# Two transformer layers: differential and latent attention, squared-ReLU MLPs, final RMS norm

A Trainium2 kernel in Tile, and a series of changes to it. Each change is traced through the code, then its result is given.

The kernel keeps the residual `res` feature-major in SBUF and runs two layers, each an attention block followed by an MLP. Each fp32 operand of `mm3` is split into a high and a low F32R part, and `mm3` adds three matmuls into one PSUM bank. `Weights` streams weight units by DMA into four `raw` slots and splits them into three-deep `wh` and `wl` slots one unit ahead of use. The classes `Filler`, `Weave` and `Later` fix the order in which the code issues projections, attention steps and delayed vector work. Tile orders the engines by data dependence and gives out slots of shared tags, 46 of them for `big` and eight PSUM banks over `acc`, `s`, `tr` and `o`; in the prologue `Engines` also keeps program order.

## The inputs

The reference program's inputs, by name, type and shape:

~~~text
x: float32 [1, 512, 1024]
attn_norm_g: float32 [2, 1024]
w_qkv_a: float32 [1, 1024, 3072]
lambda_q1: float32 [1, 64]
lambda_k1: float32 [1, 64]
lambda_q2: float32 [1, 64]
lambda_k2: float32 [1, 64]
subln_g: float32 [1, 128]
w_o_a: float32 [1, 1024, 1024]
kv_in_norm_g: float32 [1024]
w_dkv: float32 [1024, 320]
kv_norm_g: float32 [256]
w_ukv: float32 [256, 2048]
w_dq: float32 [1, 1024, 384]
q_norm_g: float32 [1, 384]
w_uq: float32 [1, 384, 1536]
w_o_b: float32 [1, 1024, 1024]
mlp_norm_g: float32 [2, 1024]
w_up: float32 [2, 1024, 4096]
w_down: float32 [2, 4096, 1024]
final_norm_g: float32 [1024]
~~~

## The kernel

This version passes the check below.

~~~python
import math
from contextlib import ExitStack
import numpy as np
import concourse.bass as bass
import concourse.tile as tile
from concourse import mybir
from concourse._compat import with_exitstack
F32 = mybir.dt.float32
F32R = mybir.dt.float32r
AF = mybir.ActivationFunctionType
ALU = mybir.AluOpType
P = 128
T = 512
NT = T // P
D = 1024
KD = D // P
DFF = 4096
NH = 8
HD = 64
EPS = 1e-6
SUBLN_EPS = 1e-5
LAMBDA_INIT = 0.8 - 0.6 * math.exp(-0.3 * 0)
SCALE_A = HD ** -0.5
SCALE_B = (128 + 64) ** -0.5
MASKED = -1e30
G_ATTN_A, G_ATTN_B, G_MLP_A, G_MLP_B, G_KVIN, G_KV, G_Q, G_SUB = 0, 8, 16, 24, 32, 40, 42, 45
G_ROWS = 46
class Engines:
    class Ordered:
        def __init__(self, owner, engine):
            self.owner, self.engine = owner, engine
        def __getattr__(self, name):
            op = getattr(self.engine, name)
            if name == "dma_start" or not self.owner.kept:
                return op
            def call(*args, **kw):
                return self.owner.tc.keep_in_program_order(op(*args, **kw))
            return call
    def __init__(self, tc):
        self.tc, self.kept = tc, False
        self.sync = tc.nc.sync
        self.vector, self.scalar, self.tensor, self.gpsimd = (
            self.Ordered(self, e) for e in (tc.nc.vector, tc.nc.scalar, tc.nc.tensor, tc.nc.gpsimd))
class Weights:
    RAW, DEPTH = 4, 3
    def __init__(self, nc, pool, size):
        self.nc, self.pool, self.size = nc, pool, size
        self.specs, self.raws, self.parts = [], [], []
        self.taken = 0
        self.eng = nc.vector
    def add(self, name, shape, loads, cols=None, outs=None, eng=None):
        self.specs.append((name, shape, loads, cols, outs, eng or self.eng))
        return len(self.specs) - 1
    def tile(self, dt, name, tag, shape, bufs):
        n = shape[1] * shape[2]
        assert n <= self.size, (name, shape)
        t = self.pool.tile([P, self.size], dt, name=name, tag=tag, bufs=bufs)
        return t[:, :n].rearrange("p (a b) -> p a b", b=shape[2])
    def load(self, upto):
        while len(self.raws) < min(upto, len(self.specs)):
            name, shape, loads, *_ = self.specs[len(self.raws)]
            raw = self.tile(F32, name + "r", "raw", shape, self.RAW)
            for to, src in loads:
                self.nc.sync.dma_start(raw[to], src)
            self.raws.append(raw)
    def prep(self, upto):
        while len(self.parts) < min(upto, len(self.specs)):
            n = len(self.parts)
            self.load(n + 1)
            name, shape, _, cols, outs, eng = self.specs[n]
            to = (P, shape[1], cols or shape[2])
            h = self.tile(F32R, name + "h", "wh", to, self.DEPTH)
            l = self.tile(F32R, name + "l", "wl", to, self.DEPTH)
            raw = self.raws[n]
            for d, v in outs or [(lambda t: t, lambda t: t)]:
                self.nc.scalar.copy(d(h), v(raw))
                eng.tensor_sub(d(l), v(raw), d(h).bitcast(F32))
            self.parts.append((h, l))
            self.raws[n] = None
            self.load(n + 1 + self.RAW)
    def get(self, n):
        assert n == self.taken, (n, self.taken, self.specs[n][0])
        self.taken += 1
        self.prep(n + 1)
        got, self.parts[n] = self.parts[n], None
        return got
    def ahead(self):
        self.prep(self.taken + 1)
class Filler:
    def __init__(self, jobs):
        self.gen = self.chain(jobs)
        self.left = sum(c for c, _ in jobs)
        self.debt = 0.0
    @staticmethod
    def chain(jobs):
        for _, job in jobs:
            yield from job()
    def pull(self, us):
        self.debt += us
        while self.debt > 0:
            c = next(self.gen, None)
            if c is None:
                self.left = self.debt = 0.0
                return
            self.debt -= c
            self.left -= c
    def drain(self):
        self.pull(1e9)
class Later:
    def __init__(self):
        self.now, self.count, self.due = 0.0, 0, []
    def add(self, us, fn):
        self.count += 1
        self.due.append((self.now + us, self.count, fn))
        self.due.sort(key=lambda d: d[:2])
    def spent(self, us):
        self.now += us
        while self.due and self.due[0][0] <= self.now:
            self.due.pop(0)[2]()
    def flush(self):
        while self.due:
            self.due.pop(0)[2]()
class Weave:
    def __init__(self):
        self.active = []
    def tick(self, share, fill):
        n = max(1, len(self.active))
        for t in list(self.active):
            if next(t, StopIteration) is StopIteration:
                self.active.remove(t)
            else:
                fill.pull(share / n)
        if not self.active:
            fill.pull(share)
    def run(self, tasks, per, fill, settle=0):
        ticks = len(tasks) * per
        n = 0
        while n < ticks or settle and self.active:
            if n % per == 0 and n < ticks:
                self.active.insert(0, tasks[n // per])
            self.tick(fill.left / max(1, ticks + settle - n), fill)
            n += 1
        fill.drain()
def side(jobs, task, every):
    fill = Filler(jobs)
    while next(task, StopIteration) is not StopIteration:
        fill.pull(every)
    fill.drain()
ALL = slice(None)
UNIT = 1152
PASS = 0.000422
SPACE = 0.7
ROPE_US = 6.5
WARM = 14
PER, LAG_P, LAG_T, LAG_O = 2, 1, 2, 2
LAG_N = (1, 1, 3, 1)
SETTLE_A, SETTLE_B = 8, 4
OP_TAGS = ("acc", "s", "acc", "s", "acc")
@with_exitstack
def trunk(ctx: ExitStack, tc: tile.TileContext, io: dict, out: bass.AP):
    nc = Engines(tc)
    PSUM = bass.MemoryType.PSUM
    const = ctx.enter_context(tc.tile_pool(name="const", bufs=1))
    wp = ctx.enter_context(tc.tile_pool(name="wp", bufs=1))
    ap = ctx.enter_context(tc.tile_pool(name="ap", bufs=1))
    ps = ctx.enter_context(tc.tile_pool(name="ps", bufs=1, space=PSUM))
    NBIG = 46
    BANKS = {"acc": 3, "s": 2, "tr": 2, "o": 1}
    def big(name, dt=F32):
        return ap.tile([P, T], dt, name=name, tag="big", bufs=NBIG)
    def small(name, n=8):
        return ap.tile([P, n], F32, name=name, tag="small", bufs=48)
    def bank(name, tag):
        return ps.tile([P, T], F32, name=name, tag=tag, bufs=BANKS[tag])
    def xs_set(name):
        t = [[ap.tile([P, 4, T], F32R, name=f"{name}{n}{m}", tag="xs", bufs=4) for m in "hl"] for n in range(2)]
        return t, [tuple(t[c // 4][m][:, c % 4, :] for m in range(2)) for c in range(KD)]
    W = Weights(nc, wp, UNIT)
    later = Later()
    def w_view(w, c0, n, k0, nk):
        return w.rearrange("(k p) m -> p k m", p=P)[:, k0:k0 + nk, c0:c0 + n]
    def w_unit(w, c0, n, k0, nk, name, **kw):
        return W.add(name, (P, nk, n), [((ALL,), w_view(w, c0, n, k0, nk))], **kw)
    def w_units(w, c0, n, name, k0=0, nk=KD, step=4):
        return [(w_unit(w, c0, n, k, min(step, k0 + nk - k), f"{name}_{k}"), k - k0, min(step, k0 + nk - k))
                for k in range(k0, k0 + nk, step)]
    def rsqrt_cols(dst, ms, eps, scale=None):
        n = ms.shape[1]
        e = small("rs_e", n)
        if scale is None:
            nc.vector.tensor_scalar_add(e, ms, eps)
        else:
            nc.vector.tensor_scalar(e, ms, scale, eps, op0=ALU.mult, op1=ALU.add)
        nc.gpsimd.tensor_tensor(dst, e, mhalf.to_broadcast([P, n]), op=ALU.pow)
    def transposes(dst, src_of, n=NT):
        for i in range(n):
            nc.tensor.transpose(dst[:, i * P:(i + 1) * P], src_of(i), ident)
    def row_wide(cols, name):
        wide = big(name + "_w")
        nc.vector.tensor_copy(wide.rearrange("p (i q) -> p i q", q=P),
                              cols.unsqueeze(2).to_broadcast([P, NT, P]))
        return wide
    def row_ps(wide, name):
        dst = bank(name + "_ps", "tr")
        transposes(dst, lambda i: wide[:, i * P:(i + 1) * P])
        return dst
    def split_into(h, l, src, scale=None):
        if scale is None:
            nc.scalar.copy(h, src)
            nc.vector.tensor_sub(l, src, h.bitcast(F32))
        else:
            nc.scalar.activation(h, src, AF.Copy, scale=scale)
            nc.vector.scalar_tensor_tensor(l, src, scale, h.bitcast(F32), op0=ALU.mult, op1=ALU.subtract)
    def split(src, name, scale=None):
        h, l = big(name + "h", F32R), big(name + "l", F32R)
        split_into(h, l, src, scale)
        return h, l
    def mm3(dst, a, b, start, stop):
        (ah, al), (bh, bl) = a, b
        nc.tensor.matmul(dst, ah, bh, start=start, stop=False)
        nc.tensor.matmul(dst, ah, bl, start=False, stop=False)
        nc.tensor.matmul(dst, al, bh, start=False, stop=stop)
        us = 3 * PASS * max(256, dst.shape[-1])
        later.spent(us)
        return us
    def sub(pair, *idx):
        return tuple(t[idx] for t in pair)
    def square_sum(src, accum, first):
        if first:
            nc.scalar.activation(accum, src, AF.Square)
        else:
            sq = big("sq")
            nc.scalar.activation(sq, src, AF.Square)
            nc.gpsimd.tensor_add(accum, accum, sq)
    def col_sums(src, dst, name):
        pair = split(src, name)
        yield
        d = bank(name + "ps", "tr")
        for i in range(NT):
            cols = slice(i * P, (i + 1) * P)
            nc.tensor.matmul(d[:, 2 * i:2 * i + 2], pair[0][:, cols], ones, start=True, stop=False)
            nc.tensor.matmul(d[:, 2 * i:2 * i + 2], pair[1][:, cols], ones, start=False, stop=True)
        nc.vector.tensor_copy(dst, d[:, 0:2 * NT:2])
    def project(units, xs, name, done, n_m=2):
        nk = sum(n for _, _, n in units)
        def job():
            dsts = [bank(f"{name}_{m}", "acc") for m in range(n_m)]
            for u, k0, n in units:
                w = W.get(u)
                for m in range(n_m):
                    for k in range(n):
                        yield mm3(dsts[m], sub(w, ALL, k, slice(m * P, (m + 1) * P)), xs[k0 + k],
                                  k0 + k == 0, k0 + k == nk - 1)
                        if m == k == 0:
                            W.ahead()
                    if k0 + n == nk:
                        done(m, dsts[m])
        return nk * n_m * 3 * PASS * T, job
    def values(units, wsel, xs, nk, rcol, got, name):
        def job(ws=None):
            if ws is None:
                ws = [(W.get(u), k0, n) for u, k0, n in units]
            for pr in range(2):
                vh, vl = big(f"{name}vh{pr}", F32R), big(f"{name}vl{pr}", F32R)
                dst = bank(f"{name}vps{pr}", "acc")
                for ii in range(2):
                    tok = slice((2 * pr + ii) * P, (2 * pr + ii + 1) * P)
                    for w, k0, n in ws:
                        for k in range(n):
                            yield mm3(dst[:, ii * 256:(ii + 1) * 256], sub(xs[k0 + k], ALL, tok),
                                      wsel(w, k), k0 + k == 0, k0 + k == nk - 1)
                for ii in range(2):
                    def part(ii=ii, dst=dst, vh=vh, vl=vl, pr=pr):
                        cols = slice(ii * 256, (ii + 1) * 256)
                        split_into(vh[:, cols], vl[:, cols], dst[:, cols], rcol[:, 2 * pr + ii:2 * pr + ii + 1])
                    later.add(ii * SPACE, part)
                got.append((vh, vl))
            W.ahead()
        return nk * NT * 3 * PASS * 256, job
    def v_of(got):
        return lambda hh: lambda j: sub(got[j // 2], ALL, slice((j % 2) * 256 + hh * P, (j % 2) * 256 + (hh + 1) * P))
    def out_proj(w, heads, h0, n, finish, name, tags=("acc",)):
        step = 2
        units = [w_unit(w, m * P, step * P, h0, n, f"{name}w{h0}{m}") for m in range(0, KD, step)]
        def job():
            for at, u in enumerate(units):
                wu = W.get(u)
                for m in range(step):
                    c = step * at + m
                    dst = bank(f"{name}{h0}{c}", tags[c % len(tags)])
                    for k in range(n):
                        yield mm3(dst, sub(wu, ALL, k, slice(m * P, (m + 1) * P)), heads[h0 + k], k == 0, k == n - 1)
                        if m == k == 0:
                            W.ahead()
                    nc.vector.tensor_add(res[:, c, :], dst, res[:, c, :])
                    if finish is not None:
                        finish(c)
        return n * KD * 3 * PASS * T, job
    HALVES = (slice(0, HD), slice(HD, P))
    def stack_q(t, name):
        got = []
        for c in range(2):
            own, other = HALVES[c], HALVES[1 - c]
            s = big(f"{name}s{c}", F32R)
            nc.scalar.copy(s[own, :], t[own, :])
            nc.vector.tensor_sub(s[other, :], t[own, :], s[own, :].bitcast(F32))
            got.append(s)
        return got
    def stack_k(t, name):
        rest = big(f"{name}l", F32R)
        got = []
        for c in range(2):
            own, other = HALVES[c], HALVES[1 - c]
            s = big(f"{name}d{c}", F32R)
            nc.scalar.copy(s[own, :], t[own, :])
            nc.vector.tensor_sub(rest[own, :], t[own, :], s[own, :].bitcast(F32))
            nc.vector.tensor_copy(s[other, :], s[own, :])
            got.append(s)
        return got, rest
    def mm2(dst, q, k, rest, c, tok, n, start):
        own = HALVES[c]
        nc.tensor.matmul(dst, q[:, tok], k[:, :n], start=start, stop=False)
        nc.tensor.matmul(dst, q[own, tok], rest[own, :n], start=False, stop=True)
        later.spent(2 * PASS * max(256, n))
    def rope(src, tabs, got, name, parts=split):
        cosr, sinr = tabs
        t, sw = big(name + "t"), big(name + "sw")
        def swap(b):
            o = (b ^ 1) * 32
            nc.scalar.copy(sw[b * 32:(b + 1) * 32, :], src[o:o + 32, :])
        def turn():
            nc.gpsimd.tensor_mul(sw, sw, sinr)
            nc.gpsimd.tensor_add(t, t, sw)
        for b in range(4):
            later.add(b * SPACE, lambda b=b: swap(b))
        later.add(SPACE, lambda: nc.vector.tensor_mul(t, src, cosr))
        later.add(4 * SPACE, turn)
        later.add(ROPE_US, lambda: got.append(parts(t, name)))
    def tables(rb, name):
        cosr, sinr = big(name + "c"), big(name + "s")
        nc.vector.tensor_mul(cosr, cos0, rb)
        nc.vector.tensor_mul(sinr, sin0, rb)
        return cosr, sinr
    def wait(ticks):
        for _ in range(ticks):
            yield
    def softmax_parts(s, i, scale, total, name):
        n = P * (i + 1)
        st = small(name + "st", 1)
        sm = big(name + "sm")
        nc.vector.tensor_tensor_reduce(
            sm[:, :n], s[:, :n], mask[:, T - n:], -scale, 3e38, ALU.add, ALU.min, st)
        nc.scalar.activation(sm[:, :n], sm[:, :n], AF.Exp, bias=st, scale=-1.0, accum_out=total)
        return sm
    class Head:
        def __init__(self, name, at, quarter, hh):
            self.name, self.at, self.quarter, self.hh = name, at, quarter, hh
            self.o = self.a = None
    def attend(hd, a, i):
        name, gq, ii = hd.name, i // 2, i % 2
        if ii == 0:
            hd.a = [ap.tile([P, 4, 2 * P], F32R, name=f"{name}at{n}{gq}", tag=f"at{n}", bufs=2) for n in "hl"]
        ath, atl = hd.a
        tr = bank(f"{name}tr{i}", "tr")
        transposes(tr, lambda j: a[:, j * P:(j + 1) * P], i + 1)
        cols = (ALL, slice(0, i + 1), slice(ii * P, (ii + 1) * P))
        src = tr[:, :(i + 1) * P].rearrange("p (j q) -> p j q", q=P)
        nc.scalar.copy(ath[cols], src)
        nc.vector.tensor_sub(atl[cols], src, ath[cols].bitcast(F32))
        if ii == 0:
            return
        yield from wait(LAG_O)
        if gq == 0:
            hd.o = bank(name + "o", "o")
        vs = hd.quarter.vs(hd.hh)
        for j in range(i + 1):
            lo = P if j == i else 0
            mm3(hd.o[:, gq * 2 * P + lo:(gq + 1) * 2 * P], vs(j), (ath[:, j, lo:], atl[:, j, lo:]), j == 0, j == i)
    def task_a(hd, i, heads):
        name, n, tok = hd.name, P * (i + 1), slice(i * P, (i + 1) * P)
        q, k = hd.quarter.qs[hd.hh], hd.quarter.ks[hd.hh]
        tot = small(name + "tot", 2)
        got = []
        for c in range(2):
            s = bank(f"{name}s{i}{c}", "s")
            mm2(s[:, :n], q[c], k[0][c], k[1], c, tok, n, True)
            got.append(softmax_parts(s, i, SCALE_A, tot[:, c:c + 1], f"{name}{i}{c}"))
        yield from wait(LAG_P)
        p0, p1 = got
        rc = small(name + "rc", 2)
        nc.vector.reciprocal(rc, tot)
        nc.vector.tensor_scalar(p1[:, :n], p1[:, :n], rc[:, 1:2], nlam, op0=ALU.mult, op1=ALU.mult)
        nc.vector.scalar_tensor_tensor(p0[:, :n], p0[:, :n], rc[:, 0:1], p1[:, :n], op0=ALU.mult, op1=ALU.add)
        yield from wait(LAG_T)
        yield from attend(hd, p0, i)
        if i < NT - 1:
            return
        yield from wait(LAG_N[0])
        osb = big(name + "osb")
        nc.scalar.copy(osb, hd.o)
        yield from wait(LAG_N[1])
        otok = bank(name + "otok", "tr")
        transposes(otok, lambda j: osb[:, j * P:(j + 1) * P])
        ss, r = small(name + "ss", 4), small(name + "r", 4)
        junk = big(name + "junk")
        for j in range(NT):
            cols = slice(j * P, (j + 1) * P)
            nc.scalar.activation(junk[:, cols], otok[:, cols], AF.Square, accum_out=ss[:, j:j + 1])
        rsqrt_cols(r, ss, SUBLN_EPS, 1.0 / P)
        yield from wait(LAG_N[2])
        wide = row_wide(r, name + "rb")
        yield from wait(LAG_N[3])
        rbo = row_ps(wide, name + "rb")
        nc.vector.scalar_tensor_tensor(osb, osb, gsub, rbo, op0=ALU.mult, op1=ALU.mult)
        heads[hd.at] = split(osb, name + "on")
    def task_b(hd, i, heads):
        name, n, tok = hd.name, P * (i + 1), slice(i * P, (i + 1) * P)
        qt = hd.quarter
        s = bank(f"{name}s{i}", "s")
        mm3(s[:, :n], sub(qt.qs[hd.hh], ALL, tok), sub(qt.ks[hd.hh], ALL, slice(0, n)), True, False)
        mm2(s[:, :n], qt.qr[0][hd.hh], *krs[0], hd.hh, tok, n, False)
        tot, rcp = small(name + "tot", 1), small(name + "rc", 1)
        p = softmax_parts(s, i, SCALE_B, tot, f"{name}{i}")
        yield from wait(LAG_P)
        nc.vector.reciprocal(rcp, tot)
        nc.vector.tensor_scalar_mul(p[:, :n], p[:, :n], rcp)
        yield from wait(LAG_T)
        yield from attend(hd, p, i)
        if i == NT - 1:
            yield from wait(LAG_N[0])
            heads[hd.at] = split(hd.o, name + "on")
    w_qkv = io["w_qkv_a"].rearrange("o d m -> (o d) m")
    w_oa = io["w_o_a"].rearrange("o d m -> (o d) m")
    w_dkv, w_ukv = io["w_dkv"], io["w_ukv"]
    w_dq = io["w_dq"].rearrange("o d m -> (o d) m")
    w_uq = io["w_uq"].rearrange("o d m -> (o d) m")
    w_ob = io["w_o_b"].rearrange("o d m -> (o d) m")
    class Quarter:
        def __init__(self):
            self.qs, self.ks, self.v = [], [], []
            self.vs = v_of(self.v)
            self.qr = []
    xs_a, xs_m0, xs_q, xs_kv, xs_m1 = [], [], [], [], []
    rt, heads_a, heads_b = [], [None] * NH, [None] * NH
    r0 = small("r0", 4)
    def qkv_jobs(qt, v_first):
        q = Quarter()
        def v_job():
            return values(w_units(w_qkv, 2 * D + 256 * qt, 256, f"wv{qt}"), lambda w, k: sub(w, ALL, k),
                          xs_a, KD, r0, q.v, f"va{qt}")
        jobs = [v_job()] if v_first else []
        if v_first:
            for u in range(2):
                W.specs[u] = W.specs[u][:-1] + (nc.gpsimd if u == 1 else nc.vector,)
        for at, nm, got, parts in ((0, "q", q.qs, stack_q), (D, "k", q.ks, stack_k)):
            jobs.append(project(w_units(w_qkv, at + 256 * qt, 256, f"w{nm}{qt}"), xs_a, f"{nm}{qt}",
                                lambda m, dst, nm=nm, got=got, parts=parts: rope(dst, rt, got, f"{nm}{qt}{m}", parts)))
        if not v_first:
            jobs.append(v_job())
        return q, jobs
    def split_for(xm, gi, ssq):
        def finish(c):
            split_into(*xm[c], res[:, c, :], g(gi + c))
            square_sum(res[:, c, :], ssq[0], c == 0)
        return finish
    ssq_m0, ssq_b, ssq_m1 = [], [], []
    W.eng = nc.gpsimd
    quarters_a, fill_a = [], []
    q, first_a = qkv_jobs(0, True)
    quarters_a.append(q)
    for qt in range(3):
        q, js = qkv_jobs(qt + 1, False)
        quarters_a.append(q)
        fill_a.append(js)
    fill_a.append([out_proj(w_oa, heads_a, 0, 4, None, "oa")])
    W.eng = nc.vector
    last_a = [out_proj(w_oa, heads_a, 4, 4, split_for(xs_m0, G_MLP_A, ssq_m0), "oa", OP_TAGS)]
    r2b = []
    def hidden(w_up, xs, half, hid, name):
        def done(m, dst):
            a = big(name + "a")
            nc.scalar.activation(a, dst, AF.Relu)
            nc.vector.tensor_mul(a, dst, a)
            hid.append(split(a, name + "h"))
        return [project(w_units(w_up, half * 2048 + mp * 256, 256, f"{name}u{half}{mp}"), xs, f"{name}u{half}{mp}", done)
                for mp in range(8)]
    def down_features(w_dn, hid, half, finish, name):
        def done(mp, m, dst):
            c = 2 * mp + m
            t = big(name + "t")
            nc.vector.tensor_mul(t, dst, r2b[0])
            (nc.gpsimd if half == 0 else nc.vector).tensor_add(res[:, c, :], res[:, c, :], t)
            if finish is not None:
                finish(c)
        return [project(w_units(w_dn, mp * 256, 256, f"{name}d{half}{mp}", k0=16 * half, nk=16), hid, f"{name}d{half}{mp}",
                        lambda m, dst, mp=mp: done(mp, m, dst)) for mp in range(4)]
    def finish_b(c):
        split_into(*xs_q[c], res[:, c, :], g(G_ATTN_B + c))
        xs_kv.append(split(res[:, c, :], f"xkv{c}", g(G_KVIN + c)))
        square_sum(res[:, c, :], ssq_b[0], c == 0)
    hid0 = [[], []]
    up0, down0 = [None, None], [None, None]
    for half in range(2):
        up0[half] = hidden(io["w_up"][0], xs_m0, half, hid0[half], "m0")
        down0[half] = down_features(io["w_down"][0], hid0[half], half, finish_b if half else None, "m0")
    us, cs = [], []
    ssq_u, ssq_c = [], []
    krs, kr_raw, tkq = [], [], {}
    def u_done(m, dst):
        us.append(split(dst, f"u{m}", g(G_Q + m)))
        square_sum(dst, ssq_u[0], m == 0)
    def c_done(m, dst):
        cs.append(split(dst, f"c{m}", g(G_KV + m)))
        square_sum(dst, ssq_c[0], m == 0)
    dq = project(w_units(w_dq, 0, 384, "wdq", step=3), xs_q, "dq", u_done, n_m=3)
    dkv = project(w_units(w_dkv, 0, 256, "wdkv"), xs_kv, "dkv", c_done)
    twice = [(lambda t, b=b: t[:, :, b * HD:(b + 1) * HD], lambda t: t) for b in range(2)]
    kr_u = w_unit(w_dkv, 256, HD, 0, KD, "wkr", cols=P, outs=twice)
    krj = project([(kr_u, 0, KD)], xs_kv, "kr", lambda m, dst: rope(dst, tkq["k"], krs, "kr"), n_m=1)
    def kvq_jobs(qt):
        q = Quarter()
        def pairs(w, k, at):
            return sub(w, ALL, k, slice(at, at + P))
        def heads_mul(kind, units, sel, xin, nk, got, nm):
            def job():
                w = W.get(units)
                for hh in range(2):
                    dst = bank(f"{nm}{qt}{hh}", "acc")
                    for k in range(nk):
                        yield mm3(dst, pairs(w, k, sel(hh)), xin[k], k == 0, k == nk - 1)
                    if hh == 0:
                        W.ahead()
                    t = big(nm + "t")
                    nc.vector.tensor_mul(t, dst, tkq[kind])
                    got.append(split(t, f"{nm}{qt}{hh}"))
                if kind == "rq":
                    dst = bank(f"qr{qt}", "acc")
                    for k in range(nk):
                        yield mm3(dst, pairs(w, k, 2 * P), xin[k], k == 0, k == nk - 1)
                    rope(dst, tkq["q"], q.qr, f"qr{qt}", stack_q)
                else:
                    w4 = tuple(t.rearrange("p k (h m) -> p k h m", h=2) for t in w)
                    _, v = values(None, lambda w, k: sub(w, ALL, k, ALL, slice(P, 2 * P)), xin, nk, tkq["rc"], q.v, f"vb{qt}")
                    yield from v([(w4, 0, nk)])
            return (2 * nk + (nk if kind == "rq" else nk * 2)) * 3 * PASS * T, job
        outs = [
            (lambda t: t[:, :, 0:2 * P].rearrange("p k (h m) -> p k h m", h=2),
             lambda t: t.rearrange("p k (h m) -> p k h m", h=2)[:, :, :, 0:P]),
            (lambda t: t[:, :, 2 * P:3 * P].rearrange("p k (h m) -> p k h m", h=2),
             lambda t: t.rearrange("p k (h m) -> p k h m", h=2)[:, :, :, P:P + HD]),
        ]
        uq = w_unit(w_uq, 384 * qt, 384, 0, 3, f"wuq{qt}", outs=outs)
        ukv = w_unit(w_ukv, 512 * qt, 512, 0, 2, f"wukv{qt}")
        return q, [heads_mul("rq", uq, lambda hh: hh * P, us, 3, q.qs, "qn"),
                   heads_mul("rc_b", ukv, lambda hh: hh * 2 * P, cs, 2, q.ks, "kn")]
    W.eng = nc.gpsimd
    quarters_b, fill_b = [], []
    q, first_b = kvq_jobs(0)
    quarters_b.append(q)
    for qt in range(3):
        q, js = kvq_jobs(qt + 1)
        quarters_b.append(q)
        fill_b.append(js)
    fill_b.append([out_proj(w_ob, heads_b, 0, 4, None, "ob")])
    W.eng = nc.vector
    last_b = [out_proj(w_ob, heads_b, 4, 4, split_for(xs_m1, G_MLP_B, ssq_m1), "ob", OP_TAGS)]
    hid1 = [[], []]
    r2c = small("r2c", 4)
    rtok = []
    fss = const.tile([P, NT, 2], F32, name="fss")
    fr = const.tile([P, NT], F32, name="fr")
    out_d = out.rearrange("o (i p) d -> (o i) p d", p=P)
    def down_tokens(w_dn, hid, half, fc, last):
        units = [(w_unit(w_dn, fc * T, T, 16 * half + k, 2, f"m1d{half}{fc}_{k}"), k) for k in range(0, 16, 2)]
        tags = ("s", "s", "tr", "tr") if (half + fc) % 2 else ("acc", "acc", "acc", "o")
        late = 2 if last else 0
        def job():
            dsts = [bank(f"m1d{half}{fc}{i}", t) for i, t in enumerate(tags)]
            def mul(i, w, k):
                for kk in range(2):
                    yield mm3(dsts[i], sub(hid[k + kk], ALL, slice(i * P, (i + 1) * P)), sub(w, ALL, kk),
                              k + kk == 0, k + kk == 15)
            for u, k in units[:8 - late]:
                w = W.get(u)
                for i in range(NT):
                    yield from mul(i, w, k)
                    if i == 1:
                        W.ahead()
                    if k == 14:
                        token_done(i, dsts[i], half, fc)
            ws = [(W.get(u), k) for u, k in units[8 - late:]]
            for i in range(NT if late else 0):
                for w, k in ws:
                    yield from mul(i, w, k)
                token_done(i, dsts[i], half, fc)
        return 16 * NT * 3 * PASS * T, job
    def token_done(i, dst, half, fc):
        t = rtok[i][fc]
        nc.vector.scalar_tensor_tensor(t, dst, r2c[:, i:i + 1], t, op0=ALU.mult, op1=ALU.add)
        if half == 0:
            return
        junk = big("fjunk")
        nc.scalar.activation(junk, t, AF.Square, accum_out=fss[:, i, fc:fc + 1])
        if fc == 0:
            nc.gpsimd.tensor_mul(t, t, gfin[:, :T])
            return
        s = small("fs", 1)
        f = fr[:, i:i + 1]
        nc.vector.tensor_add(s, fss[:, i, 0:1], fss[:, i, 1:2])
        rsqrt_cols(f, s, EPS, 1.0 / D)
        o0 = rtok[i][0]
        nc.scalar.activation(o0, o0, AF.Copy, scale=f)
        nc.scalar.dma_start(out_d[i][:, :T], o0)
        nc.vector.scalar_tensor_tensor(t, t, f, gfin[:, T:], op0=ALU.mult, op1=ALU.mult)
        nc.sync.dma_start(out_d[i][:, T:], t)
    up1, down1 = [None, None], [None, None]
    for half in range(2):
        up1[half] = hidden(io["w_up"][1], xs_m1, half, hid1[half], "m1")
        down1[half] = [down_tokens(io["w_down"][1], hid1[half], half, fc, half == 1 and fc == 1) for fc in range(2)]
    x_d = io["x"].rearrange("o (i p) d -> (o i) p d", p=P)
    xt = [[big(f"xt{i}{n}") for n in range(2)] for i in range(NT)]
    def load_x(i, eng):
        for n in range(2):
            eng.dma_start(xt[i][n], x_d[i][:, n * T:(n + 1) * T])
    ident = const.tile([P, P], F32, name="ident")
    gcol = const.tile([P, G_ROWS], F32, name="gcol")
    cos0 = const.tile([P, T], F32, name="cos0")
    sin0 = const.tile([P, T], F32, name="sin0")
    mask = const.tile([P, T], F32, name="mask")
    lam4 = const.tile([P, 4, HD], F32, name="lam4")
    gfin = const.tile([P, D], F32, name="gfin")
    def gain_rows(to, *names):
        at = 0
        for name, n in names:
            src = io[name]
            if len(src.shape) == 2:
                src = src.rearrange("l d -> (l d)")
            nc.sync.dma_start(to[at:at + n, :], src.rearrange("(r p) -> r p", p=P))
            at += n
    def gain_cols(rows, n, at):
        gps = bank(f"gps{at}", "o")
        nc.tensor.transpose(gps[:, :n], rows, ident[:n, :n])
        nc.scalar.copy(gcol[:, at:at + n], gps[:, :n])
    def g(i):
        return gcol[:, i:i + 1]
    grow_attn = const.tile([16, P], F32, name="grow_attn")
    grow_rest = const.tile([G_ROWS - 16, P], F32, name="grow_rest")
    load_x(0, nc.sync)
    nc.scalar.dma_start(ident, io["c_ident"])
    gain_rows(grow_attn, ("attn_norm_g", 16))
    W.load(2)
    for i in range(1, NT):
        load_x(i, nc.sync)
    W.load(4)
    gain_rows(grow_rest, ("mlp_norm_g", 16), ("kv_in_norm_g", 8), ("kv_norm_g", 2), ("q_norm_g", 3), ("subln_g", 1))
    nc.sync.dma_start(cos0, io["c_cos"])
    nc.sync.dma_start(sin0, io["c_sin"])
    nc.sync.dma_start(mask, io["c_mask"])
    for n, name in enumerate(("lambda_q1", "lambda_k1", "lambda_q2", "lambda_k2")):
        nc.sync.dma_start(lam4[:, n, :], io[name].broadcast_to([P, HD]))
    nc.sync.dma_start(gfin, io["final_norm_g"].rearrange("(o d) -> o d", o=1).broadcast_to([P, D]))
    mhalf = const.tile([P, 1], F32, name="mhalf")
    nc.kept = True
    nc.vector.memset(mhalf, -0.5)
    ones = const.tile([P, 2], F32R, name="ones")
    nc.vector.memset(ones.bitcast(F32), 1.0)
    idle = big("idle", F32R)
    nc.vector.memset(idle.bitcast(F32), 0.0)
    warm = bank("warm", "s")
    for _ in range(WARM):
        nc.tensor.matmul(warm, idle[:, :P], idle, start=True, stop=True)
    lexp = const.tile([P, 2], F32, name="lexp")
    nc.scalar.activation(lexp[:, 0:1], mhalf, AF.Exp)
    if True:
        gain_cols(grow_attn, 16, G_ATTN_A)
    res = const.tile([P, KD, T], F32, name="res")
    xa, pairs_a = xs_set("xa")
    xs_a += pairs_a
    ss0 = small("ss0", 8)
    def turn_x(i):
        tok = slice(i * P, (i + 1) * P)
        for n in range(2):
            tr = bank(f"xT{i}{n}", "tr")
            transposes(tr, lambda c: xt[i][n][:, c * P:(c + 1) * P])
            tr4 = tr.rearrange("p (c q) -> p c q", q=P)
            x32 = big(f"x32{i}{n}")
            x4 = x32.rearrange("p (c q) -> p c q", q=P)
            nc.vector.tensor_mul(x4, tr4, gcol[:, G_ATTN_A + 4 * n:G_ATTN_A + 4 * n + 4].unsqueeze(2).to_broadcast([P, 4, P]))
            if n:
                nc.scalar.copy(res[:, 4 * n:4 * n + 4, tok], tr4)
            else:
                nc.vector.tensor_copy(res[:, 4 * n:4 * n + 4, tok], tr4)
            h, l = xa[n]
            nc.scalar.copy(h[:, :, tok], x4)
            (nc.gpsimd if n else nc.vector).tensor_sub(l[:, :, tok], x4, h[:, :, tok].bitcast(F32))
    def sum_x(i):
        junk = big(f"junk{i}")
        for n in range(2):
            nc.scalar.activation(junk, xt[i][n], AF.Square, accum_out=ss0[:, 2 * i + n:2 * i + n + 1])
        if i % 2:
            ms = small("ms0", 2)
            nc.vector.tensor_add(ms, ss0[:, 2 * i - 2:2 * i + 2:2], ss0[:, 2 * i - 1:2 * i + 2:2])
            rsqrt_cols(r0[:, i - 1:i + 1], ms, EPS, 1.0 / D)
    fill = Filler(first_a)
    v_tile = first_a[0][0] / NT
    turn_x(0)
    W.prep(1)
    turn_x(1)
    W.prep(2)
    sum_x(0)
    fill.pull(v_tile)
    turn_x(2)
    sum_x(1)
    fill.pull(v_tile)
    turn_x(3)
    sum_x(2)
    fill.pull(v_tile)
    sum_x(3)
    gain_cols(grow_rest, G_ROWS - 16, 16)
    wide = row_wide(r0, "rb0")
    lprod = const.tile([P, 2, HD], F32, name="lprod")
    lsum = const.tile([P, 2], F32, name="lsum")
    nc.vector.tensor_mul(lprod, lam4[:, 0::2, :], lam4[:, 1::2, :])
    nc.vector.reduce_sum(lsum, lprod, axis=mybir.AxisListType.X)
    nc.scalar.activation(lexp, lsum, AF.Exp)
    nlam = const.tile([P, 1], F32, name="nlam")
    nc.vector.tensor_sub(nlam, lexp[:, 1:2], lexp[:, 0:1])
    nc.vector.tensor_scalar_add(nlam, nlam, -LAMBDA_INIT)
    gsub = const.tile([P, 1], F32, name="gsub")
    nc.vector.tensor_scalar_mul(gsub, g(G_SUB), 1.0 - LAMBDA_INIT)
    fill.pull(v_tile)
    nc.kept = False
    rt += tables(row_ps(wide, "rb0"), "ta")
    fill.drain()
    weave = Weave()
    for qt in range(4):
        tasks = [task_a(hd, i, heads_a)
                 for hd in (Head(f"a{qt}{hh}", 2 * qt + hh, quarters_a[qt], hh) for hh in range(2)) for i in range(NT)]
        fill = Filler(fill_a[qt])
        if qt == 0:
            fill.pull(5.0)
        later.flush()
        weave.run(tasks, PER, fill, SETTLE_A if qt == 3 else 0)
    _, pairs_m = xs_set("xm")
    xs_m0 += pairs_m
    ssq_m0.append(big("ssq_m0"))
    Filler(last_a).drain()
    def mlp_scale(ssq, r2, name):
        ssc, r = small(name + "ssc", 4), small(name + "r", 4)
        yield from col_sums(ssq, ssc, name + "cs")
        rsqrt_cols(r, ssc, EPS, 1.0 / D)
        nc.vector.tensor_mul(r2, r, r)
        yield
    def scale0():
        yield
        r2 = small("m0r2", 4)
        yield from mlp_scale(ssq_m0[0], r2, "m0")
        w = row_wide(r2, "m0rb")
        yield
        t = big("m0r2b")
        nc.scalar.copy(t, row_ps(w, "m0rb"))
        r2b.append(t)
    side(up0[0], scale0(), 10.0)
    Filler(down0[0] + up0[1]).drain()
    _, pairs_q = xs_set("xq")
    xs_q += pairs_q
    ssq_b.append(big("ssq_b"))
    Filler(down0[1]).drain()
    rB, r2B = small("rB", 4), small("r2B", 4)
    ssq_u.append(big("ssq_u"))
    ssq_c.append(big("ssq_c"))
    def scale_b():
        s = small("bssc", 4)
        yield from col_sums(ssq_b[0], s, "csb")
        rsqrt_cols(rB, s, EPS, 1.0 / D)
        nc.vector.tensor_mul(r2B, rB, rB)
        w = row_wide(rB, "rbB")
        yield
        tkq["k"] = tables(row_ps(w, "rbB"), "tk")
    def latent_scale(ssq, n, name):
        s, r = small(name + "s", 4), small(name + "r", 4)
        yield from col_sums(ssq, s, name + "cs")
        nc.vector.tensor_mul(s, s, r2B)
        rsqrt_cols(r, s, EPS, 1.0 / n)
        nc.vector.tensor_mul(r, r, rB)
        w = row_wide(r, name + "rb")
        yield
        t = big(name + "rbs")
        nc.scalar.copy(t, row_ps(w, name + "rb"))
        return r, t
    def scale_u():
        _, tkq["rq"] = yield from latent_scale(ssq_u[0], 384, "lq")
        yield
        tkq["q"] = tables(tkq["rq"], "tq")
    def scale_c():
        tkq["rc"], tkq["rc_b"] = yield from latent_scale(ssq_c[0], 256, "lc")
    def stages(gen, *at):
        for us in at:
            later.add(us, lambda: next(gen, None))
    stages(scale_b(), 5.0, 8.5, 12.0)
    stages(scale_u(), 20.5, 23.5, 27.0, 28.5)
    stages(scale_c(), 28.0, 31.0, 34.5)
    Filler([dq, dkv, krj] + first_b).drain()
    for qt in range(4):
        tasks = [task_b(hd, i, heads_b)
                 for hd in (Head(f"b{qt}{hh}", 2 * qt + hh, quarters_b[qt], hh) for hh in range(2)) for i in range(NT)]
        fill = Filler(fill_b[qt])
        if qt == 0:
            fill.pull(3.0)
        later.flush()
        weave.run(tasks, PER, fill, SETTLE_B if qt == 3 else 0)
    _, pairs_m = xs_set("xn")
    xs_m1 += pairs_m
    ssq_m1.append(big("ssq_m1"))
    Filler(last_b).drain()
    def scale1():
        yield
        yield from mlp_scale(ssq_m1[0], r2c, "m1")
        for i in range(NT):
            rtok.append([big(f"rt{i}{n}") for n in range(2)])
            for n in range(2):
                tr = bank(f"rT{i}{n}", "tr")
                transposes(tr, lambda c: res[:, 4 * n + c, i * P:(i + 1) * P])
                nc.scalar.copy(rtok[i][n], tr)
                yield
    side(up1[0], scale1(), 4.0)
    Filler(down1[0] + up1[1] + down1[1]).drain()
_INS = [
    "x", "attn_norm_g", "w_qkv_a", "lambda_q1", "lambda_k1", "lambda_q2", "lambda_k2", "subln_g", "w_o_a",
    "kv_in_norm_g", "w_dkv", "kv_norm_g", "w_ukv", "w_dq", "q_norm_g", "w_uq", "w_o_b",
    "mlp_norm_g", "w_up", "w_down", "final_norm_g",
]
def _constants():
    f = np.float32
    pos = np.arange(T, dtype=f)
    inv = (f(10000.0) ** (-np.arange(0, HD, 2, dtype=f) / f(HD))).astype(f)
    ang = (pos[:, None] * inv[None, :]).astype(f)
    cos, sin = np.cos(ang).astype(f).T, np.sin(ang).astype(f).T
    mask = np.zeros((P, T), f)
    mask[:, T - P:] = np.where(np.arange(P)[None, :] <= np.arange(P)[:, None], f(0), f(MASKED))
    return {
        "c_ident": np.eye(P, dtype=f),
        "c_cos": np.ascontiguousarray(np.concatenate([cos] * 4)),
        "c_sin": np.ascontiguousarray(np.concatenate([-sin, sin] * 2)),
        "c_mask": mask,
    }
def kernel(**inputs):
    import concourse.bacc as bacc
    from concourse.bass_utils import run_bass_kernel_spmd
    nc = bacc.Bacc("TRN2", target_bir_lowering=False, num_devices=1, dynamic_dma_scratch_size=1024)
    arrays, io = {}, {}
    given = {n: np.ascontiguousarray(inputs[n]) for n in _INS}
    given.update(_constants())
    for name, a in given.items():
        arrays[f"in_{name}"] = a
        io[name] = nc.dram_tensor(f"in_{name}", a.shape, mybir.dt.from_np(a.dtype), kind="ExternalInput").ap()
    out = nc.dram_tensor("out", (1, T, D), F32, kind="ExternalOutput").ap()
    with tile.TileContext(nc) as tc:
        trunk(tc, io, out)
    r = run_bass_kernel_spmd(nc, [arrays], core_ids=[0])
    return r.results[0]["out"]
~~~

## The check

Each version is built for the chip and then run in the instruction-level simulator with its race detector on. The run must end, and the outputs must be finite and agree with the reference within bounds. A version can fail by a data race (a PSUM bank conflict among them), a semaphore race, a deadlock, NaN or inf, wrong values, a read of memory that it has not written, or a refusal by the build. The simulator fills memory that was never written with NaN and refuses most reads of bytes that still belong to an earlier tile. Tile gives a tile its slot at its first write; tiles of one tag take their slots in the order in which the code first writes them, while other ready work may be reordered; a deadlock over slots is found when the kernel is built.

## Change 1, to the kernel above

~~~diff
--- before.py
+++ after.py
@@ -25,22 +25,6 @@
 MASKED = -1e30
 G_ATTN_A, G_ATTN_B, G_MLP_A, G_MLP_B, G_KVIN, G_KV, G_Q, G_SUB = 0, 8, 16, 24, 32, 40, 42, 45
 G_ROWS = 46
-class Engines:
-    class Ordered:
-        def __init__(self, owner, engine):
-            self.owner, self.engine = owner, engine
-        def __getattr__(self, name):
-            op = getattr(self.engine, name)
-            if name == "dma_start" or not self.owner.kept:
-                return op
-            def call(*args, **kw):
-                return self.owner.tc.keep_in_program_order(op(*args, **kw))
-            return call
-    def __init__(self, tc):
-        self.tc, self.kept = tc, False
-        self.sync = tc.nc.sync
-        self.vector, self.scalar, self.tensor, self.gpsimd = (
-            self.Ordered(self, e) for e in (tc.nc.vector, tc.nc.scalar, tc.nc.tensor, tc.nc.gpsimd))
 class Weights:
     RAW, DEPTH = 4, 3
     def __init__(self, nc, pool, size):
@@ -158,7 +142,7 @@
 OP_TAGS = ("acc", "s", "acc", "s", "acc")
 @with_exitstack
 def trunk(ctx: ExitStack, tc: tile.TileContext, io: dict, out: bass.AP):
-    nc = Engines(tc)
+    nc = tc.nc
     PSUM = bass.MemoryType.PSUM
     const = ctx.enter_context(tc.tile_pool(name="const", bufs=1))
     wp = ctx.enter_context(tc.tile_pool(name="wp", bufs=1))
@@ -450,8 +434,7 @@
                           xs_a, KD, r0, q.v, f"va{qt}")
         jobs = [v_job()] if v_first else []
         if v_first:
-            for u in range(2):
-                W.specs[u] = W.specs[u][:-1] + (nc.gpsimd if u == 1 else nc.vector,)
+            W.specs[0] = W.specs[0][:-1] + (nc.vector,)
         for at, nm, got, parts in ((0, "q", q.qs, stack_q), (D, "k", q.ks, stack_k)):
             jobs.append(project(w_units(w_qkv, at + 256 * qt, 256, f"w{nm}{qt}"), xs_a, f"{nm}{qt}",
                                 lambda m, dst, nm=nm, got=got, parts=parts: rope(dst, rt, got, f"{nm}{qt}{m}", parts)))
@@ -660,7 +643,6 @@
         nc.sync.dma_start(lam4[:, n, :], io[name].broadcast_to([P, HD]))
     nc.sync.dma_start(gfin, io["final_norm_g"].rearrange("(o d) -> o d", o=1).broadcast_to([P, D]))
     mhalf = const.tile([P, 1], F32, name="mhalf")
-    nc.kept = True
     nc.vector.memset(mhalf, -0.5)
     ones = const.tile([P, 2], F32R, name="ones")
     nc.vector.memset(ones.bitcast(F32), 1.0)
@@ -671,7 +653,7 @@
         nc.tensor.matmul(warm, idle[:, :P], idle, start=True, stop=True)
     lexp = const.tile([P, 2], F32, name="lexp")
     nc.scalar.activation(lexp[:, 0:1], mhalf, AF.Exp)
-    if True:
+    with tc.high_priority():
         gain_cols(grow_attn, 16, G_ATTN_A)
     res = const.tile([P, KD, T], F32, name="res")
     xa, pairs_a = xs_set("xa")
@@ -703,19 +685,15 @@
             rsqrt_cols(r0[:, i - 1:i + 1], ms, EPS, 1.0 / D)
     fill = Filler(first_a)
     v_tile = first_a[0][0] / NT
-    turn_x(0)
-    W.prep(1)
-    turn_x(1)
+    with tc.high_priority():
+        turn_x(0)
     W.prep(2)
-    sum_x(0)
-    fill.pull(v_tile)
-    turn_x(2)
-    sum_x(1)
-    fill.pull(v_tile)
-    turn_x(3)
-    sum_x(2)
-    fill.pull(v_tile)
-    sum_x(3)
+    for i in range(1, NT):
+        turn_x(i)
+        sum_x(i - 1)
+        if i < NT - 1:
+            fill.pull(v_tile)
+    sum_x(NT - 1)
     gain_cols(grow_rest, G_ROWS - 16, 16)
     wide = row_wide(r0, "rb0")
     lprod = const.tile([P, 2, HD], F32, name="lprod")
~~~

The change removes the `Engines` wrapper so that `nc` is `tc.nc`, puts the first `gain_cols` and `turn_x(0)` under `tc.high_priority()`, and loops over the remaining `turn_x` calls. Two things are to be checked: whether the prologue's `tr`, `acc` and `big` tiles all get slots without `keep_in_program_order`, and whether `tc.nc` accepts the assignment `nc.kept = False` that stays in the code.

Before `tables` the code names 26 `big` tiles: eight `xt`, `idle`, eight `x32`, four `junk`, four value halves and the wide row. `tables` adds two, so 28 of 46 slots suffice with nothing released. `tr` has two banks. Each `xT` tile is read by one `tensor_mul` and one copy into `res`, and neither needs a later `tr` tile, so the next tile waits only on earlier work. Priority reorders ready work, not the first writes within a tag. The value job takes two of three `acc` banks. Three pulls of eight steps leave its last eight to `fill.drain()`, after `rt` is filled. From there on the kernel above also runs with `kept` False. The slots are found.

`tc.nc` is the `bacc.Bacc` object and carries all five engines. `nc.kept = False` puts an attribute on that Python object; its only reader, `self.owner.kept`, left with `Engines`. `W.specs[1]` keeps `nc.gpsimd` from `W.eng`, the engine it had before. The assignment has no effect.

Verdict: it passes the check.

Result: the version passed the check.

## Change 2, to the kernel above

~~~diff
--- before.py
+++ after.py
@@ -151,7 +151,7 @@
 PASS = 0.000422
 SPACE = 0.7
 ROPE_US = 6.5
-WARM = 14
+WARM = 9
 PER, LAG_P, LAG_T, LAG_O = 2, 1, 2, 2
 LAG_N = (1, 1, 3, 1)
 SETTLE_A, SETTLE_B = 8, 4
@@ -679,20 +679,23 @@
     ss0 = small("ss0", 8)
     def turn_x(i):
         tok = slice(i * P, (i + 1) * P)
+        trs = [bank(f"xT{i}{n}", "tr") for n in range(2)]
         for n in range(2):
-            tr = bank(f"xT{i}{n}", "tr")
-            transposes(tr, lambda c: xt[i][n][:, c * P:(c + 1) * P])
-            tr4 = tr.rearrange("p (c q) -> p c q", q=P)
-            x32 = big(f"x32{i}{n}")
-            x4 = x32.rearrange("p (c q) -> p c q", q=P)
-            nc.vector.tensor_mul(x4, tr4, gcol[:, G_ATTN_A + 4 * n:G_ATTN_A + 4 * n + 4].unsqueeze(2).to_broadcast([P, 4, P]))
-            if n:
-                nc.scalar.copy(res[:, 4 * n:4 * n + 4, tok], tr4)
-            else:
-                nc.vector.tensor_copy(res[:, 4 * n:4 * n + 4, tok], tr4)
+            transposes(trs[n], lambda c: xt[i][n][:, c * P:(c + 1) * P])
+        yield
+        tr4 = [t.rearrange("p (c q) -> p c q", q=P) for t in trs]
+        x4 = [big(f"x32{i}{n}").rearrange("p (c q) -> p c q", q=P) for n in range(2)]
+        for n in range(2):
+            gains = gcol[:, G_ATTN_A + 4 * n:G_ATTN_A + 4 * n + 4]
+            nc.vector.tensor_mul(x4[n], tr4[n], gains.unsqueeze(2).to_broadcast([P, 4, P]))
+        nc.vector.tensor_copy(res[:, 0:4, tok], tr4[0])
+        for n in range(2):
+            nc.scalar.copy(xa[n][0][:, :, tok], x4[n])
+        nc.scalar.copy(res[:, 4:8, tok], tr4[1])
+        for n, eng in enumerate((nc.vector, nc.gpsimd)):
             h, l = xa[n]
-            nc.scalar.copy(h[:, :, tok], x4)
-            (nc.gpsimd if n else nc.vector).tensor_sub(l[:, :, tok], x4, h[:, :, tok].bitcast(F32))
+            eng.tensor_sub(l[:, :, tok], x4[n], h[:, :, tok].bitcast(F32))
+        yield
     def sum_x(i):
         junk = big(f"junk{i}")
         for n in range(2):
@@ -703,16 +706,17 @@
             rsqrt_cols(r0[:, i - 1:i + 1], ms, EPS, 1.0 / D)
     fill = Filler(first_a)
     v_tile = first_a[0][0] / NT
-    turn_x(0)
-    W.prep(1)
-    turn_x(1)
+    turns = [turn_x(i) for i in range(NT)]
+    next(turns[0])
+    next(turns[0])
+    next(turns[1])
     W.prep(2)
-    sum_x(0)
-    fill.pull(v_tile)
-    turn_x(2)
-    sum_x(1)
-    fill.pull(v_tile)
-    turn_x(3)
+    next(turns[1])
+    for i in range(NT - 2):
+        sum_x(i)
+        fill.pull(v_tile)
+        next(turns[i + 2])
+        next(turns[i + 2])
     sum_x(2)
     fill.pull(v_tile)
     sum_x(3)
~~~

The change makes `turn_x` a generator that fills both `tr` banks before reading either, regroups its copies, steps it from the prologue, and lowers `WARM` to 9. Two things are to be checked: whether both `tr` banks of one turn can be released before the next turn's transposes in kept order, and whether each token's `xa` halves are written before `fill.pull` issues matmuls that read them.

`trs` takes both `tr` banks and the first step of a turn issues eight transposes into them. The second step issues every reader: `nc.vector.tensor_mul` on each bank, `nc.vector.tensor_copy` from `tr4[0]` and `nc.scalar.copy` from `tr4[1]`. Both steps of turn 0 are issued before `next(turns[1])`, and both steps of each later turn before the next one. Beyond the work kept ahead of them, which needs no later `tr` tile, the readers need only those transposes, `gcol` columns 0 to 7, which `gain_cols` wrote earlier, and `x32` slots, of which `big` has plenty. The two banks are free for the next turn.

Each second step writes `h` by `nc.scalar.copy` and `l` by `tensor_sub` for both halves of its token block. Turns 0 and 1 are complete before the first pull, whose eight steps read block 0. Turn 2 is complete before the second pull, turn 3 before the third. Even one extra step from rounding reads a finished block. The first two `part` calls read `r0` columns 0 and 1, which `sum_x(1)` writes ahead of the second pull. The generator's final `yield` lets every second `next` return, and no line reads `warm`, so nine warm matmuls change no value.

Verdict: it passes the check.

Result: the version passed the check.

## Change 3, to the kernel above

~~~diff
--- before.py
+++ after.py
@@ -46,7 +46,7 @@
     def __init__(self, nc, pool, size):
         self.nc, self.pool, self.size = nc, pool, size
         self.specs, self.raws, self.parts = [], [], []
-        self.taken = 0
+        self.taken = self.split = 0
         self.eng = nc.vector
     def add(self, name, shape, loads, cols=None, outs=None, eng=None):
         self.specs.append((name, shape, loads, cols, outs, eng or self.eng))
@@ -63,7 +63,7 @@
             for to, src in loads:
                 self.nc.sync.dma_start(raw[to], src)
             self.raws.append(raw)
-    def prep(self, upto):
+    def prep_h(self, upto):
         while len(self.parts) < min(upto, len(self.specs)):
             n = len(self.parts)
             self.load(n + 1)
@@ -71,12 +71,19 @@
             to = (P, shape[1], cols or shape[2])
             h = self.tile(F32R, name + "h", "wh", to, self.DEPTH)
             l = self.tile(F32R, name + "l", "wl", to, self.DEPTH)
-            raw = self.raws[n]
             for d, v in outs or [(lambda t: t, lambda t: t)]:
-                self.nc.scalar.copy(d(h), v(raw))
-                eng.tensor_sub(d(l), v(raw), d(h).bitcast(F32))
+                self.nc.scalar.copy(d(h), v(self.raws[n]))
             self.parts.append((h, l))
+    def prep(self, upto):
+        self.prep_h(upto)
+        while self.split < min(upto, len(self.specs)):
+            n = self.split
+            name, shape, _, cols, outs, eng = self.specs[n]
+            h, l = self.parts[n]
+            for d, v in outs or [(lambda t: t, lambda t: t)]:
+                eng.tensor_sub(d(l), v(self.raws[n]), d(h).bitcast(F32))
             self.raws[n] = None
+            self.split += 1
             self.load(n + 1 + self.RAW)
     def get(self, n):
         assert n == self.taken, (n, self.taken, self.specs[n][0])
@@ -151,7 +158,7 @@
 PASS = 0.000422
 SPACE = 0.7
 ROPE_US = 6.5
-WARM = 14
+WARM = (9, 8)
 PER, LAG_P, LAG_T, LAG_O = 2, 1, 2, 2
 LAG_N = (1, 1, 3, 1)
 SETTLE_A, SETTLE_B = 8, 4
@@ -275,7 +282,7 @@
                         split_into(vh[:, cols], vl[:, cols], dst[:, cols], rcol[:, 2 * pr + ii:2 * pr + ii + 1])
                     later.add(ii * SPACE, part)
                 got.append((vh, vl))
-            W.ahead()
+                W.ahead()
         return nk * NT * 3 * PASS * 256, job
     def v_of(got):
         return lambda hh: lambda j: sub(got[j // 2], ALL, slice((j % 2) * 256 + hh * P, (j % 2) * 256 + (hh + 1) * P))
@@ -451,7 +458,7 @@
         jobs = [v_job()] if v_first else []
         if v_first:
             for u in range(2):
-                W.specs[u] = W.specs[u][:-1] + (nc.gpsimd if u == 1 else nc.vector,)
+                W.specs[u] = W.specs[u][:-1] + (nc.vector,)
         for at, nm, got, parts in ((0, "q", q.qs, stack_q), (D, "k", q.ks, stack_k)):
             jobs.append(project(w_units(w_qkv, at + 256 * qt, 256, f"w{nm}{qt}"), xs_a, f"{nm}{qt}",
                                 lambda m, dst, nm=nm, got=got, parts=parts: rope(dst, rt, got, f"{nm}{qt}{m}", parts)))
@@ -666,9 +673,11 @@
     nc.vector.memset(ones.bitcast(F32), 1.0)
     idle = big("idle", F32R)
     nc.vector.memset(idle.bitcast(F32), 0.0)
-    warm = bank("warm", "s")
-    for _ in range(WARM):
-        nc.tensor.matmul(warm, idle[:, :P], idle, start=True, stop=True)
+    def keep_warm(n):
+        warm = bank("warm", "o")
+        for _ in range(n):
+            nc.tensor.matmul(warm, idle[:, :P], idle, start=True, stop=True)
+    keep_warm(WARM[0])
     lexp = const.tile([P, 2], F32, name="lexp")
     nc.scalar.activation(lexp[:, 0:1], mhalf, AF.Exp)
     if True:
@@ -704,19 +713,19 @@
     fill = Filler(first_a)
     v_tile = first_a[0][0] / NT
     turn_x(0)
-    W.prep(1)
-    turn_x(1)
     W.prep(2)
-    sum_x(0)
-    fill.pull(v_tile)
-    turn_x(2)
-    sum_x(1)
-    fill.pull(v_tile)
-    turn_x(3)
-    sum_x(2)
-    fill.pull(v_tile)
-    sum_x(3)
-    gain_cols(grow_rest, G_ROWS - 16, 16)
+    for i in range(1, NT):
+        turn_x(i)
+        sum_x(i - 1)
+        if i < NT - 1:
+            fill.pull(v_tile)
+    sum_x(NT - 1)
+    nc.scalar.dma_start(cos0, io["c_cos"])
+    nc.scalar.dma_start(sin0, io["c_sin"])
+    nc.scalar.dma_start(mask, io["c_mask"])
+    for n, name in enumerate(("lambda_q1", "lambda_k1", "lambda_q2", "lambda_k2")):
+        nc.scalar.dma_start(lam4[:, n, :], io[name].broadcast_to([P, HD]))
+    nc.scalar.dma_start(gfin, io["final_norm_g"].rearrange("(o d) -> o d", o=1).broadcast_to([P, D]))
     wide = row_wide(r0, "rb0")
     lprod = const.tile([P, 2, HD], F32, name="lprod")
     lsum = const.tile([P, 2], F32, name="lsum")
~~~

The change splits `Weights.prep` into `prep_h` and `prep`, moves the `warm` matmuls to the `o` bank, and rewrites the prologue's `turn_x` loop, constant loads and `gain_cols` calls. Two things are to be checked: whether a `raw` slot is refilled only after both the copy and `tensor_sub` have read it, and whether every `gcol` column that `g` returns is written before its first read.

`prep` first calls `prep_h`, which issues `self.nc.scalar.copy(d(h), v(self.raws[n]))`. Its own loop then issues `eng.tensor_sub` on the same `self.raws[n]`, and only after that calls `self.load(n + 1 + self.RAW)`. With `RAW` = 4 that load writes raw `n + 4`, the next user of the slot of raw `n`, and Tile holds it until both readers are done. The refill order holds.

`gcol` has `G_ROWS` = 46 columns. Its only writer is `nc.scalar.copy(gcol[:, at:at + n], gps[:, :n])` inside `gain_cols`. The changed code calls that once, with `grow_attn`, 16 and `G_ATTN_A`, which covers columns 0 to 15. The diff deletes `gain_cols(grow_rest, G_ROWS - 16, 16)` and adds no call in its stead; `gain_rows` still loads `grow_rest`, but nothing transposes it.

`turn_x` reads columns 0 to 7 only. The next reader in code order is `nc.vector.tensor_scalar_mul(gsub, g(G_SUB), 1.0 - LAMBDA_INIT)`, with `G_SUB` = 45. That column was never written, so the read meets uninitialised bytes of `gcol`. `gsub` and every gain from column 16 on would come from bytes that no instruction wrote.

Verdict: it reads memory that it has not written, or goes out of bounds.

Result: the version read memory that it had not written, or went out of bounds.

~~~text
RuntimeError: Attempt to read data for sbuf tensor gcol_80 (id: 19) accessed memory that's uninitialized
~~~

## Change 4, on top of change 1

~~~diff
--- before.py
+++ after.py
@@ -685,15 +685,19 @@
             rsqrt_cols(r0[:, i - 1:i + 1], ms, EPS, 1.0 / D)
     fill = Filler(first_a)
     v_tile = first_a[0][0] / NT
-    with tc.high_priority():
-        turn_x(0)
+    turn_x(0)
+    W.prep(1)
+    turn_x(1)
     W.prep(2)
-    for i in range(1, NT):
-        turn_x(i)
-        sum_x(i - 1)
-        if i < NT - 1:
-            fill.pull(v_tile)
-    sum_x(NT - 1)
+    sum_x(0)
+    fill.pull(v_tile)
+    turn_x(2)
+    sum_x(1)
+    fill.pull(v_tile)
+    turn_x(3)
+    sum_x(2)
+    fill.pull(v_tile)
+    sum_x(3)
     gain_cols(grow_rest, G_ROWS - 16, 16)
     wide = row_wide(r0, "rb0")
     lprod = const.tile([P, 2, HD], F32, name="lprod")
@@ -706,8 +710,7 @@
     nc.vector.tensor_scalar_add(nlam, nlam, -LAMBDA_INIT)
     gsub = const.tile([P, 1], F32, name="gsub")
     nc.vector.tensor_scalar_mul(gsub, g(G_SUB), 1.0 - LAMBDA_INIT)
-    fill.pull(v_tile)
-    nc.kept = False
+    fill.pull(2 * v_tile)
     rt += tables(row_ps(wide, "rb0"), "ta")
     fill.drain()
     weave = Weave()
@@ -833,7 +836,7 @@
         arrays[f"in_{name}"] = a
         io[name] = nc.dram_tensor(f"in_{name}", a.shape, mybir.dt.from_np(a.dtype), kind="ExternalInput").ap()
     out = nc.dram_tensor("out", (1, T, D), F32, kind="ExternalOutput").ap()
-    with tile.TileContext(nc) as tc:
+    with tile.TileContext(nc, linearize=True) as tc:
         trunk(tc, io, out)
     r = run_bass_kernel_spmd(nc, [arrays], core_ids=[0])
     return r.results[0]["out"]
~~~

The change restores the unrolled `turn_x` and `W.prep` sequence, pulls `2 * v_tile` before `tables`, drops `nc.kept = False`, and builds under `linearize=True`. Two things are to be checked: whether every `big` tile, such as `sq` under `finish_b` while `hid0[1]` and `xs_kv` are live, finds a slot in linear order, and whether `rt` is filled before `project` first calls `rope`.

`down0[1]` runs four jobs, `mp` = 0 to 3, and each reads all sixteen pairs of `hid0[1]`. Those 32 `big` tiles therefore stay live until the matmuls of `mp` = 3. `m0r2b` is read up to `c` = 7, and `ssq_b` is live through the later `col_sums`. `finish_b` adds one `xkv` pair per `c`, and the pairs wait for `dkv` and `krj`. After the split at `c` = 5 the count is 32 + 2 + 12 = 46, all of `NBIG`; the temporary `t` is already released.

Next comes `sq = big("sq")`, first written by `nc.scalar.activation(sq, src, AF.Square)`. It needs a 47th slot. The earliest slots to come back are those of `hid0[1][0]`, after its matmuls in `mp` = 3. In linear order these stand behind the activation on `sq`, and that activation cannot go without a slot. The circle is closed.

Earlier in the code, three pulls and `fill.pull(2 * v_tile)` give 40 units: 32 for the value job and eight for about four `q0` steps. `rope` needs twelve, so `rt` is filled in time, and the build stops at `sq`.

Verdict: it deadlocks.

Result: the version deadlocked.

~~~text
DeadlockException: Deadlock detected!
Tile sq_5242 (needed by I-5243, InstActivation from kernel.py::217) is waiting for a slot of tag 'big' of pool 'ap' (bufs=46); all of that tag's slots are held by m0hh_4249, m0hh_4268, m0hh_4325, m0hh_4344, m0hh_4401, m0hh_4420, m0hh_4477, m0hh_4496, m0hh_4553, m0hh_4572, m0hh_4629, m0hh_4648, m0hh_4705, m0hh_4724, m0hh_4781, m0hh_4800, m0hl_4250, m0hl_4269, m0hl_4326, m0hl_4345, m0hl_4402, m0hl_4421, m0hl_4478, m0hl_4497, m0hl_4554, m0hl_4573, m0hl_4630, m0hl_4649, m0hl_4706, m0hl_4725, m0hl_4782, m0hl_4801, m0r2b_3360, ssq_b_4808, xkv0h_4924, xkv0l_4925, xkv1h_4946, xkv1l_4947, xkv2h_5068, x [cut]
If the tiles on a line above must be live at the same time, raise bufs= for their tag or give some of them another tag.
  line 839, in kernel: with tile.TileContext(nc, linearize=True) as tc:
~~~

## Change 5, on top of change 1

~~~diff
--- before.py
+++ after.py
@@ -25,6 +25,22 @@
 MASKED = -1e30
 G_ATTN_A, G_ATTN_B, G_MLP_A, G_MLP_B, G_KVIN, G_KV, G_Q, G_SUB = 0, 8, 16, 24, 32, 40, 42, 45
 G_ROWS = 46
+class Engines:
+    class Ordered:
+        def __init__(self, owner, engine):
+            self.owner, self.engine = owner, engine
+        def __getattr__(self, name):
+            op = getattr(self.engine, name)
+            if name == "dma_start" or not self.owner.kept:
+                return op
+            def call(*args, **kw):
+                return self.owner.tc.keep_in_program_order(op(*args, **kw))
+            return call
+    def __init__(self, tc):
+        self.tc, self.kept = tc, False
+        self.sync = tc.nc.sync
+        self.vector, self.scalar, self.tensor, self.gpsimd = (
+            self.Ordered(self, e) for e in (tc.nc.vector, tc.nc.scalar, tc.nc.tensor, tc.nc.gpsimd))
 class Weights:
     RAW, DEPTH = 4, 3
     def __init__(self, nc, pool, size):
@@ -706,8 +722,7 @@
     nc.vector.tensor_scalar_add(nlam, nlam, -LAMBDA_INIT)
     gsub = const.tile([P, 1], F32, name="gsub")
     nc.vector.tensor_scalar_mul(gsub, g(G_SUB), 1.0 - LAMBDA_INIT)
-    fill.pull(v_tile)
-    nc.kept = False
+    fill.pull(2 * v_tile)
     rt += tables(row_ps(wide, "rb0"), "ta")
     fill.drain()
     weave = Weave()
@@ -833,7 +848,7 @@
         arrays[f"in_{name}"] = a
         io[name] = nc.dram_tensor(f"in_{name}", a.shape, mybir.dt.from_np(a.dtype), kind="ExternalInput").ap()
     out = nc.dram_tensor("out", (1, T, D), F32, kind="ExternalOutput").ap()
-    with tile.TileContext(nc) as tc:
+    with tile.TileContext(nc, linearize=True) as tc:
         trunk(tc, io, out)
     r = run_bass_kernel_spmd(nc, [arrays], core_ids=[0])
     return r.results[0]["out"]
~~~

The change adds back the `Engines` class without using it, pulls `2 * v_tile` before `tables`, drops `nc.kept = False`, and builds under `linearize=True`. Two things are to be checked: whether `turn_x(0)` under `tc.high_priority()` fits the linear order after its loads and `gain_cols`, and whether the 46 `big` slots cover all tiles live at each point of that order, `finish_b` included.

`turn_x(0)` reads `xt[0]`, `ident` and `gcol` columns 0 to 7. `load_x(0, nc.sync)`, the `ident` load and `gain_cols(grow_attn, 16, G_ATTN_A)` all stand above it in the code, so a linear order issues them first. It fills two `tr` banks one after the other, each with its readers behind it. That place holds; the returned `Engines` class is never instantiated, since `nc = tc.nc` stays.

During `down0[1]` the `big` tag carries 32 halves of `hid0[1]`, `m0r2b` and `ssq_b`, 34 in all. `finish_b` adds two `xkv` tiles per `c`. At `c` = 4 that makes 44, and `sq` fits as the 45th. At `c` = 5, the second output of `mp` = 2, it makes 46, and `sq` finds no slot.

Each holder has a reader further down: `mp` = 3 for every `hid0[1]` pair, `c` = 6 and 7 for `m0r2b`, `dkv` for `xkv`, and the add that follows `sq` for `ssq_b`. Under `linearize=True` none of them may pass the `Square` activation on `sq`, which itself waits for one of them. No step is left that can be scheduled.

Verdict: it deadlocks.

Result: the version deadlocked.

~~~text
DeadlockException: Deadlock detected!
Tile sq_5242 (needed by I-5243, InstActivation from kernel.py::233) is waiting for a slot of tag 'big' of pool 'ap' (bufs=46); all of that tag's slots are held by m0hh_4249, m0hh_4268, m0hh_4325, m0hh_4344, m0hh_4401, m0hh_4420, m0hh_4477, m0hh_4496, m0hh_4553, m0hh_4572, m0hh_4629, m0hh_4648, m0hh_4705, m0hh_4724, m0hh_4781, m0hh_4800, m0hl_4250, m0hl_4269, m0hl_4326, m0hl_4345, m0hl_4402, m0hl_4421, m0hl_4478, m0hl_4497, m0hl_4554, m0hl_4573, m0hl_4630, m0hl_4649, m0hl_4706, m0hl_4725, m0hl_4782, m0hl_4801, m0r2b_3360, ssq_b_4808, xkv0h_4924, xkv0l_4925, xkv1h_4946, xkv1l_4947, xkv2h_5068, x [cut]
If the tiles on a line above must be live at the same time, raise bufs= for their tag or give some of them another tag.
  line 851, in kernel: with tile.TileContext(nc, linearize=True) as tc:
~~~
